# A change to a kernel

A Trainium2 kernel in raw Bass. Each change is traced through the code before it is run; then its result is given, and at the end why.

## The inputs

From the reference program:

~~~python
D_MODEL = 1024
BATCH = 1
SEQ = 256
DEPTH = 1
HEAD_DIM = 64
QBLOCK = 128
EPS = 1e-5
SWA_HEADS = 8
SWA_KV_HEADS = 2
SWA_WINDOW = 128
DIFF_HEADS = 4
NSA_HEADS = 8
NSA_KV_HEADS = 2
CMP_BLOCK = 32
CMP_STRIDE = 16
CMP_HIDDEN = 256
SEL_BLOCK = 64
SEL_TOPN = 16
SEL_QCHUNK = 32
NSA_WINDOW = 512
BRANCH_WIDTH = 512
N_BRANCHES = 3
N_EXPERTS = 32
TOP_K = 4
D_EXPERT = D_MODEL
SWIGLU_LIMIT = 7.0
SWIGLU_ALPHA = 1.702
MOE_BLOCK = 128
A_Q = SWA_HEADS * HEAD_DIM
A_KV = SWA_KV_HEADS * HEAD_DIM
B_QK = DIFF_HEADS * 2 * HEAD_DIM
B_V = DIFF_HEADS * 2 * HEAD_DIM
C_Q = NSA_HEADS * HEAD_DIM
C_KV = NSA_KV_HEADS * HEAD_DIM
NSA_GATES = NSA_HEADS * 3
MERGE_GATES = N_BRANCHES * D_MODEL
IN_SPLITS = (A_Q, A_KV, A_KV, B_QK, B_QK, B_V, C_Q, C_KV, C_KV, C_KV, C_KV, C_KV, C_KV, NSA_GATES, MERGE_GATES)
IN_WIDTH = sum(IN_SPLITS)
DEPTH_2 = 2
GRID_W = 64
CTX_LEN = 256
N_MOD = 9
D_FF = 2816
NA_HEADS = 8
NA_HEAD_DIM = 64
NA_WIDTH = NA_HEADS * NA_HEAD_DIM
NA_KH = 8
NA_KW = 16
def setup_inputs(seed=0):
    out = dict(first_inputs(seed))
    for name, value in second_inputs(seed + 1).items():
        if name != "x":
            out[name + "_2"] = value
    return out
def setup_inputs(seed=0):
    import zlib
    import numpy as np
    out = dict(_drawn_inputs(seed))
    spreads = {}
    factors = {'b_in': 3.574,
     'sinks': 7.095,
     'diff_lambda': 5.343,
     'cmp_pos': 5.94,
     'cmp_b1': 8.0,
     'cmp_b2': 8.0,
     'router_b': 3.652,
     'exp_b1': 8.0,
     'exp_b2': 8.0,
     'mod_b_2': 3.183,
     'norm_g_2': 3.962,
     'na_rpb_2': 8.0,
     'final_g_2': 2.865}
    for name, (base, spread) in spreads.items():
        noise = np.random.default_rng([zlib.crc32(name.encode()), seed]).standard_normal(out[name].shape)
        drawn = base * np.exp(spread * noise) if base else spread * noise
        out[name] = jnp.asarray(drawn.astype(out[name].dtype))
    for name, factor in factors.items():
        out[name] = (out[name] * factor).astype(out[name].dtype)
    return out
~~~

## The kernel

This version passes the check below. Parts that the changes do not touch are left out, as marked.

~~~python
from contextlib import ExitStack
import numpy as np
import concourse.bass as bass
from concourse import mybir
ALU = mybir.AluOpType
ACT = mybir.ActivationFunctionType
F32 = mybir.dt.float32
F32R = mybir.dt.float32r
BF16 = mybir.dt.bfloat16
I32 = mybir.dt.int32
AX_X = mybir.AxisListType.X
P = 128
D = 1024
T = 256
DC = D // P
TB = T // P
EPS1, EPS2 = 1e-5, 1e-6
# ... lines 18 to 20 left out
NCMP = (T - 32) // 16 + 1
# ... lines 22 to 25 left out
N_MOD = 9
GRID_W, ROWS = 64, T // 64
# ... lines 28 to 36 left out
RING2, HIGHS = 8, 4
# ... lines 38 to 64 left out
ATT = [(kind, blk, g) for kind in ("swa", "slc", "win", "diff") for blk in range(TB) for g in range(2)]
NA_STEPS = [(blk, pair) for blk in range(TB) for pair in range(4)]
MODS = [(1, 0, g, 1) for g in range(6)] + [(2, layer, g, 2 if (layer, g) < (0, 5) else 1)
                                           for layer in range(2) for g in range(N_MOD)]
MOD_SUMS = 3
# ... lines 70 to 97 left out
        self.slots, self.stream = {}, []
# ... lines 99 to 101 left out
        self.place, self.landing, self.before = [], [], []
        self.since_mods = 0
        self.holder, self.times, self.places = {}, {}, RING1
        self.split_at, self.split_no = [], {}
# ... lines 106 to 115 left out
    def unit(self, name, n=1):
        self.units[name] = self.n_units
        self.n_units += n
    def load(self, name, sources):
        self.slots[name] = len(self.stream)
        self.stream += sources
    def gemm(self, name, tensor, index, k_chunks, col0, cols, n_units, mods_every=0, mods_end=0, split=False):
        self.unit(name, n_units)
        self.slots[name] = []
        before = self.n_mod_slots
        for k in range(0, k_chunks, 2):
            self.slots[name].append(len(self.stream))
            if k + 2 < k_chunks:
                self.n_slot_signals += 1
                self.released[len(self.stream)] = ("slots", self.n_slot_signals)
            else:
                self.released[len(self.stream)] = ("units", self.n_units)
            if split:
                self.split_no[len(self.stream)] = len(self.split_at)
                self.split_at.append(len(self.stream))
            self.stream.append((tensor, index, k, 2, col0, cols))
            self.since_mods += 1
            if self.n_mod_slots < 4 * mods_end and self.since_mods >= mods_every:
                self.mod_slots(1)
                self.since_mods = 0
        self.mods_after[name] = [n for n in range(len(MODS)) if before < 4 * n + 4 <= self.n_mod_slots]
        for n in self.mods_after[name]:
            self.unit(mod_unit(n))
    def piece(self, name, z):
        self.unit(name)
        self.slots[name] = len(self.stream)
# ... lines 147 to 156 left out
def make_plan():
# ... lines 158 to 162 left out
    for n, (c0, nc_) in enumerate(Z_PASSES):
# ... lines 164 to 217 left out
        p.released[len(p.stream) - OVER_SLOTS + j] = (kind, base + n)
    p.placed()
# ... lines 220 to 226 stand in the diff
            p.since_mods = -2
        for ab in range(2):
            for n, (c0, nc_) in enumerate(FFN_PASSES):
                p.gemm(f"ffn{e}_{'ab'[ab]}{n}", "ffn_w13", f, DC, ab * FF + c0 * P, nc_ * P, 2,
# ... lines 231 to 268 left out
    return buffers, earlier
MOD_BUFFERS, MOD_BUFFER_BEFORE = mod_buffers()
# ... lines 271 to 281 stand in the diff
    def done(self, ins):
        ins.then_inc(self.sem, 1)
        self.n += 1
    def settle(self):
        self.eng.wait_ge(self.sem, self.n if self.turn is None else self.turn * self.per_turn + self.n)
    def link(self, ins):
        self.done(ins)
        self.settle()
    def enter(self, turn, per_turn):
        self.turn, self.per_turn, self.first = turn, per_turn, self.n
# ... lines 292 to 294 left out
def build(nc, ins, out):
    with ExitStack() as ctx:
# ... lines 297 to 299 left out
        def sem(name):
            if name not in sems:
                sems[name] = ctx.enter_context(nc.semaphore(name))
            return sems[name]
# ... lines 304 to 309 left out
        xT = sb("xT", [P, DC, T])
        hT_at = -(-nc.sbuf_base // 32) * 32
        hT = sb("hT", [P, DC, T])
        rstd = sb("rstd", [P, 2, T])
        cs = sb("cs", [P, DC])
        cs2 = sb("cs2", [P, DC, 2])
        mod1 = sb("mod1", [P, 6, DC])
        mod2 = sb("mod2", [P, 2, N_MOD, DC, 2])
        mod_sums = sb("mod_sums", [P, MOD_SUMS, D])
        stats = sb("stats", [P, 4, len(ATT), 4])
        small = sb("small", [P, 704])
# ... lines 321 to 325 left out
        def vec(name, *dims):
            at, width = VEC_AT[name]
            v = vecs[:, at:at + width]
            return v
# ... lines 330 to 332 left out
        ident, ones, before = const("ident"), const("ones"), const("before")
# ... lines 334 to 354 left out
        merged = area(13312, DC, T)
        merge_tmp = area(15360, 4, T)
        cT = area(0, DC, T)
        acc = area(2048, DC, T)
# ... lines 359 to 372 left out
        rpb = area(15360, TB * 8, T)
# ... lines 374 to 376 left out
        cat = area(7168, DC, T)
# ... lines 378 to 395 left out
        h_low = sb_at("h_low", [P, DC, T], F32R, hT_at)
        h_high = sb_at("h_high", [P, DC, T], F32R, arena_at + 4 * 2048)
# ... lines 398 to 400 left out
        slots_used = sem("slots_used")
        psum_full = sem("psum_full")
        psum_free = [sem(f"psum_free{i}") for i in range(4)]
        dve_steps = sem("dve_steps")
        def unit(u):
            return psum[:, u % 4, :]
        def open_unit(pe, u, turn=None, per_turn=0, free=None):
            n = u // 4
            if turn is not None:
                pe.wait_ge((free or psum_free)[u % 4], turn * (per_turn // 4) + n)
            elif n:
                pe.wait_ge((free or psum_free)[u % 4], n)
        def await_unit(eng, u, turn=None, per_turn=0, full=None):
            eng.wait_ge(full or psum_full, u + 1 if turn is None else turn * per_turn + (u + 1))
        def await_freed(eng, u, turn=None, per_turn=0, free=None):
            n = u // 4 + 1
            eng.wait_ge((free or psum_free)[u % 4], n if turn is None else turn * (per_turn // 4) + n)
        def await_slot(pe, s):
            pe.wait_ge(landed[PLAN.place[s]], 16 * PLAN.landing[s])
        def await_release(eng, s):
            kind, n = PLAN.released[s]
            eng.wait_ge({"slots": slots_used, "units": psum_full, "mods": sem("mod_slots_used")}[kind], n)
        def slot_ap(s, rows=2, cols=D):
            return ring[:, PLAN.place[s], 0:rows * cols].rearrange("p (k n) -> p k n", k=rows)
        def high_ap(m, cols):
            return w_high[:, m % HIGHS, 0:2 * cols].rearrange("p (k n) -> p k n", k=2)
        def low_ap(s, cols):
# ... lines 428 to 434 stand in the diff
            return v.rearrange("p b (k n) -> p b k n", k=per_bank)
        def banked(ap, per_bank):
            return ap.rearrange("p (b k) n -> p b k n", k=per_bank)
        def source(entry):
            name, index, k0, rows, c0, cols = entry
# ... lines 440 to 457 left out
            def unit(self, name):
                return psum[:, self.place(name), :]
            def await_unit(self, eng, name):
                eng.wait_ge(self.full, self.full_base + (self.number(name) + 1))
            def await_freed(self, eng, name):
                eng.wait_ge(self.free[self.place(name)], self.free_base[self.place(name)] + (self.use(name) + 1))
            def open_unit(self, eng, name):
                eng.wait_ge(self.free[self.place(name)], self.free_base[self.place(name)] + self.use(name))
            def free_unit(self, ins_, name):
                ins_.then_inc(self.free[self.place(name)], 1)
# ... lines 468 to 473 left out
            def await_slot(self, eng, j):
                place = PLAN.place[PLAN.moe_slot + j]
                times = j // RING2 + 1 if self.x else PLAN.landing[PLAN.moe_slot + j]
                eng.wait_ge((landed_x if self.x else landed)[place],
                            self.turn * (16 * TURN_SLOTS // RING2) + 16 * times)
        def over_turn(expert=None):
            c = first_turn(PAIRS, (expert,))
            c.units, c.places = OVER_UNITS, OVER_PLACES
            return c
# ... lines 483 to 491 left out
        def load_pair(sp, c, before_turn=None, slots=range(TURN_SLOTS)):
# ... lines 493 to 518 left out
        def _(sp):
# ... lines 520 to 525 left out
            sp.dma_start(xT[:, :, :], ins["xT"].rearrange("(k p) t -> p k t", p=P)).then_inc(sem("x_landed"), 16)
            stream(0, PLAN.moe_slot)
            def before_first(j):
                if PLAN.before[PLAN.moe_slot + j] is not None:
                    await_release(sp, PLAN.before[PLAN.moe_slot + j])
# ... lines 531 to 533 left out
            load_pair(sp, over_turn(busiest_expert(sp)), None, OVER_AT)
            with sp.If(many(sp) > CAP):
                sp.wait_ge(psum_full, PLAN.after_moe)
# ... lines 537 to 545 stand in the diff
            mask = const("col_mask")[:, None, :].broadcast_to([P, TB * 8 * ROWS, GRID_W])
            view = area(15360, TB * 8 * ROWS, GRID_W)
            pool.tensor_tensor(view, view, mask, ALU.add).then_inc(sem("rpb_masked"), 1)
            pool.wait_ge(sem("x_ready"), 7)
# ... lines 550 to 552 left out
        def _(act):
            act.dma_start(vecs[:, :], ins["vecs"]).then_inc(sem("vecs_landed"), 16)
            act.dma_start(consts[:, :], ins["consts"]).then_inc(sem("consts_landed"), 16)
            act.wait_ge(sem("vecs_landed"), 16)
            act.activation(cs[:, :], vec("c"), ACT.Silu).then_inc(sem("cond_ready"), 1)
# ... lines 558 to 569 stand in the diff
            norm(0, xT[:, :, :], hT[:, :, :])
            act.wait_ge(sem("lambda_dots"), 1)
            act.activation(small[:, 412:414], small[:, 410:412], ACT.Exp).then_inc(sem("lambda_exp"), 1)
            await_unit(act, U[mod_unit(1)])
            act.dma_start(alibi_full, ins["alibi_full"]).then_inc(sem("alibi_landed"), 16)
            act.dma_start(alibi_near, ins["alibi_near"]).then_inc(sem("alibi_landed"), 16)
# ... lines 576 to 581 left out
            def piece(name, z, dst):
                u = U[name]
                await_unit(act, u)
                for j in range(2):
                    last = act.activation(dst[:, j, :], unit(u)[:, j * T:(j + 1) * T], ACT.Identity,
                                          bias=vec("b_in")[:, z + j:z + j + 1])
# ... lines 588 to 611 left out
            def exps(s):
# ... lines 613 to 616 left out
                for j in range(4):
                    src = unit(u)[:, j * T:j * T + kw]
                    last = act.activation(probs[:, s % 2, j * T:j * T + kw], src, ACT.Exp,
                                          bias=stats[:, 1, s, j:j + 1], accum_out=stats[:, 2, s, j:j + 1])
# ... lines 621 to 623 left out
            def turned(s):
                kind, blk, g = ATT[s]
# ... lines 626 to 637 left out
            for b in range(3):
                await_freed(act, U[f"mpiece{4 * b + 3}"])
                some = gm[:, b * DC:(b + 1) * DC, :]
                act.activation(some, some, ACT.Sigmoid).then_inc(sem("merge_gates"), 1)
            act.wait_ge(sem("subln_mean"), 1)
            act.activation(small[:, 400:408], small[:, 400:408], ACT.Sqrt).then_inc(sem("subln_root"), 1)
            for b in range(3):
                u = U["branch_turn"] + b
# ... lines 646 to 655 stand in the diff
                act.activation(h_nat_high[:, n, :], unit(u)[:, :], ACT.Copy).then_inc(sem("h_nat_high_ready"), 1)
            route = small[:, 0:448]
            for b in range(TB):
                act.wait_ge(sem("top_ready"), b + 1)
                act.activation(route[:, 128 + 32 * b:160 + 32 * b], route[:, 36 * b:36 * b + 32], ACT.Exp,
                               bias=route[:, 88 + b:89 + b]).then_inc(sem("route_exp"), 1)
            u = U["gate_turn"]
            await_unit(act, u)
            act.activation(gateT[0:N_EXPERTS, :], unit(u)[0:N_EXPERTS, 0:T], ACT.Copy).then_inc(psum_free[u % 4], 1)
# ... lines 665 to 729 left out
            with act.If(many(act) > CAP):
                act.wait_ge(psum_full, PLAN.after_moe)
                def before_pairs(r):
                    for half in range(2):
                        act.wait_ge(full_x, r * ROUND_UNITS + (TURN_UNITS + half + 1))
# ... lines 735 to 747 stand in the diff
                    m = highs[0]
                    s = PLAN.split_at[m]
                    cols = PLAN.stream[s][5]
                    if m < HIGHS:
                        await_release(act, moe_end - HIGHS + m)
                    else:
                        await_release(act, PLAN.split_at[m - HIGHS])
                    await_slot(act, s)
# ... lines 756 to 765 stand in the diff
                    high_parts(ahead_of(name))
                    for half in range(2):
# ... lines 768 to 773 left out
                for n, (c0, nc_) in enumerate(FFN_PASSES):
                    name = f"ffn{e}_b{n}"
                    high_parts(ahead_of(name))
                    for half in range(2):
# ... lines 778 to 780 left out
                        act.activation(m_high[:, c:c + k, :], hm[:, c:c + k, :], ACT.Copy).then_inc(
                            sem("m_high_ready"), 1)
# ... lines 783 to 792 stand in the diff
                split_h(4)
            def norm_tokens():
                norm(5, xT[:, :, :], hT[:, :, :])
# ... lines 796 to 807 left out
            act.wait_ge(sem("x_ready"), 4)
# ... lines 809 to 821 left out
            def na_exps(s):
# ... lines 823 to 826 left out
                for j in range(2):
                    last = act.activation(na_probs[:, j, :], unit(u)[:, 512 * j:512 * j + 512], ACT.Exp,
                                          bias=stats[:, 1, s, j:j + 1], accum_out=stats[:, 2, s, j:j + 1])
# ... lines 830 to 852 left out
            norm(10, xT[:, :, :], hT[:, :, :])
            split_h(10)
            ffn(4)
# ... lines 856 to 885 stand in the diff
                    s = slots[k // 2]
                    wh, wl = high_ap(PLAN.split_no[s], n_chunks * P), low_ap(s, n_chunks * P)
                    for j in range(4 * half, min(4 * half + 4, n_chunks)):
                        dst = unit(u0 + half)[:, (j % 4) * T:(j % 4 + 1) * T]
                        cols = slice(j * P, (j + 1) * P)
                        first, last = k == 0 and j % 2 == 0, k == k_chunks - 1
                        pe.matmul(dst, wh[:, k % 2, cols], high[:, k, :], start=first, stop=False,
                                  skip_group_check=True)
                        pe.matmul(dst, wh[:, k % 2, cols], low[:, k, :], start=False, stop=False,
                                  skip_group_check=True)
                        mm = pe.matmul(dst, wl[:, k % 2, cols], high[:, k, :], start=False, stop=last,
                                       skip_group_check=True)
                    if last:
                        mm.then_inc(psum_full, 1)
                    if half == 1 and k % 2 == 1 and not last:
                        mm.then_inc(slots_used, 1)
                def await_parts(k):
                    if k % 2 == 0:
                        pe.wait_ge(sem("w_split"), PLAN.split_no[slots[k // 2]] + 1)
                        if parts_ready:
                            parts_ready(k)
                for half in range(2):
                    open_unit(pe, u0 + half)
                together = k_chunks - 4 if halves_last else k_chunks
# ... lines 910 to 919 left out
                return lambda k: pe.wait_ge(sem("h_parts"), H_PARTS * (n - 3) + k // 2 + 1)
            def mod_sum(n):
# ... lines 922 to 930 left out
                mm.then_inc(psum_full, 1)
            def mod_sums_of(name):
                for n in PLAN.mods_after[name]:
                    mod_sum(n)
            def norm(n, squares):
# ... lines 936 to 944 stand in the diff
            pe.wait_ge(sem("consts_landed"), 16)
            norm(0, hT)
            mod_sum(0)
            mod_sum(1)
            def first_parts(k):
                if k < DC - 2:
                    pe.wait_ge(sem("h0_parts"), k // 2 + 1)
                else:
                    pe.wait_ge(sem("h_ready"), 1)
# ... lines 954 to 1082 left out
            for br in range(3):
# ... lines 1084 to 1089 left out
                mm.then_inc(psum_full, 1)
            for br in range(3):
                await_freed(pe, U["branch_turn"] + br)
# ... lines 1093 to 1109 stand in the diff
                for k in range(DC):
                    mm = pe.matmul(unit(u)[:, b * N_EXPERTS:(b + 1) * N_EXPERTS], hT[:, k, b * P:(b + 1) * P],
                                   rw[:, k, :], start=(k == 0), stop=(k == DC - 1))
            mm.then_inc(psum_full, 1)
# ... lines 1114 to 1256 left out
            pe.sem_inc(psum_full, U["norm2"] - PLAN.after_moe)
            for q in range(4):
                if MOE_USES[q] < max(MOE_USES):
                    pe.sem_inc(psum_free[q], max(MOE_USES) - MOE_USES[q])
            norm(2, hT)
            def ffn(e, normed, norm_between=None):
# ... lines 1263 to 1267 left out
                if norm_between is not None:
                    norm(norm_between, hT)
# ... lines 1270 to 1276 stand in the diff
            split_gemm("even_vu", DC, DC, h_high, h_low)
            norm(6, hT)
            split_gemm("even_ctx", DC, DC, h_high, h_low, after_norm(6))
# ... lines 1280 to 1321 left out
            for s in range(len(NA_STEPS)):
                if s + 1 < len(NA_STEPS):
                    na_scores(s + 1)
                blk, pair = NA_STEPS[s]
# ... lines 1326 to 1341 left out
                mm.then_inc(psum_full, 1)
# ... lines 1343 to 1345 left out
            for c in range(4):
                for b in range(TB):
                    mm = pe.transpose(unit(u)[:, c * T + b * P:c * T + (b + 1) * P], na_o[:, b, c * P:(c + 1) * P],
                                      ident)
# ... lines 1350 to 1356 stand in the diff
            norm(9, hT)
# ... lines 1358 to 1364 stand in the diff
        @block.vector
        def _(dve):
            steps = Steps(dve, dve_steps)
# ... lines 1368 to 1372 left out
            def free(ins_, u):
                ins_.then_inc(psum_free[u % 4], 1)
# ... lines 1375 to 1380 left out
            def mod_slot(i):
                n, pair = divmod(i, 4)
                block_, layer, g, conds = MODS[n]
# ... lines 1384 to 1430 left out
            def root(n, eps):
                u = U[f"norm{n}"]
                await_unit(dve, u)
                free(dve.tensor_scalar(rstd[:, 0, :], unit(u)[:, 0:T], 1.0 / D, eps, ALU.mult, ALU.add), u)
                dve.wait_ge(sem("root_ready"), n + 1)
# ... lines 1436 to 1462 stand in the diff
            for i in range(4):
                mod_slot(i)
            root(0, EPS1)
# ... lines 1466 to 1469 left out
            dve.tensor_reduce(small[:, 410:412], lp[:, 0::2, :], AX_X, ALU.add).then_inc(sem("lambda_dots"), 1)
# ... lines 1471 to 1627 left out
            for br in range(3):
                mods_of(f"branch{br}")
                for half in range(2):
                    u = U[f"branch{br}"] + half
                    gate = gm[:, br * DC + 4 * half:br * DC + 4 * half + 4, :]
                    dst = merged[:, 4 * half:4 * half + 4, :]
# ... lines 1634 to 1646 left out
            def add_to(dst, u0, gate):
                for k in range(DC):
                    u = u0 + k // 4
                    if k % 4 == 0:
                        await_unit(dve, u)
                    last = dve.scalar_tensor_tensor(dst[:, k, :], unit(u)[:, (k % 4) * T:(k % 4 + 1) * T],
# ... lines 1653 to 1658 stand in the diff
            norm(1, xT[:, :, :], hT[:, :, :], mod1[:, 4, :], mod1[:, 3, :], EPS1)
            E = N_EXPERTS
# ... lines 1661 to 1744 left out
            def low(c, *slots):
                for j in slots:
                    dve.wait_ge(sem("expert_high_ready" + c.x), c.turn * TURN_SLOTS + (j + 1))
# ... lines 1748 to 1753 stand in the diff
                def biased(dst, name, e, chunk):
                    bias = vecs[:, bass.ds(c.experts[e] * (2 * DC) + (b1 + chunk), DC)]
# ... lines 1756 to 1763 left out
                def up_half(e):
# ... lines 1765 to 1769 left out
                    dve.tensor_tensor(hid[e][:, :, 1, :], ub, hid[e][:, :, 0, :].bitcast(F32), ALU.subtract).then_inc(
                        sem("expert_hidden" + c.x), 1)
                    dve.wait_ge(sem("expert_hidden" + c.x), c.turn * 2 + (e + 1))
                def add_result():
                    for half in range(2):
                        name = "result" + "b" * half
                        c.await_unit(dve, name)
                        dst = acc[:, 4 * half:4 * half + 4, :]
# ... lines 1778 to 1790 stand in the diff
                low(c, 11, 12, 13, 14, 15)
                up_half(0)
# ... lines 1793 to 1800 left out
                add_result()
            low(first_turn(0), 0, 1, 2)
            with dve.Fori(0, PAIRS) as i:
# ... lines 1804 to 1814 stand in the diff
                def before_pairs(r):
                    dve.tensor_scalar(place2[:, :, 0:E], place2[:, :, 0:E], -float(CAP), None, ALU.add).then_inc(
# ... lines 1817 to 1820 left out
                def later(c, last=False):
                    steps_x.n = 0
# ... lines 1823 to 1834 stand in the diff
            lows, mods_done, at = [0], [4 * L1_MODS], [moe_end]
            def low_parts(until):
                for s in range(at[0], until):
                    if s in PLAN.split_no:
                        m, cols = PLAN.split_no[s], PLAN.stream[s][5]
                        dve.wait_ge(sem("w_high_ready"), m + 1)
                        dve.tensor_tensor(low_ap(s, cols), slot_ap(s, 2, cols), high_ap(m, cols).bitcast(F32),
                                          ALU.subtract).then_inc(sem("w_split"), 1)
                    elif mods_done[0] < len(PLAN.mod_at) and PLAN.mod_at[mods_done[0]] == s:
                        mod_slot(mods_done[0])
                        mods_done[0] += 1
                at[0] = max(at[0], until)
# ... lines 1847 to 1849 left out
            def ffn(e, layer, which, between=None):
# ... lines 1851 to 1854 left out
                for n, (c0, nc_) in enumerate(FFN_PASSES):
                    low_parts(ahead_of(f"ffn{e}_b{n}"))
                    for half in range(2):
                        k = min(4, nc_ - 4 * half)
                        u = U[f"ffn{e}_b{n}"] + half
                        dst = hm[:, c0 + 4 * half:c0 + 4 * half + k, :]
# ... lines 1861 to 1863 left out
                    for half in range(2):
# ... lines 1865 to 1867 left out
                        dve.tensor_tensor(m_low[:, c:c + k, :], hm[:, c:c + k, :],
                                          m_high[:, c:c + k, :].bitcast(F32), ALU.subtract).then_inc(
                            sem("ffn_hidden"), 1)
                    modulations_of(f"ffn{e}_b{n}")
                if between:
                    between()
# ... lines 1874 to 1882 stand in the diff
            low_parts(ahead_of("even_vu"))
            norm2(6, 0, 1, 1)
            low_parts(ahead_of("even_ctx"))
# ... lines 1886 to 1892 left out
            def na_soft(s):
                blk, pair = NA_STEPS[s]
# ... lines 1895 to 1903 left out
            for s in range(len(NA_STEPS)):
                if s + 1 < len(NA_STEPS):
                    na_soft(s + 1)
                blk, pair = NA_STEPS[s]
# ... lines 1908 to 1944 left out
                dve.tensor_tensor(y, y, conv_b[:, 2 * part:2 * part + 2, :], ALU.mult).then_inc(sem("conv_ready"), 1)
# ... lines 1946 to 2004 left out
    vec = {
        "c": cols(a["c"]), "mod_b": cols(a["mod_b"]), "norm1": cols(a["norm1_g"]), "norm2": cols(a["norm2_g"]),
        "b_in": cols(mixer_columns(a["b_in"])), "final1": cols(a["final_g"]),
        "exp_b1": cols(a["exp_b1"]),
        "cmp_pos": cols(a["cmp_pos"]), "cmp_b1": cols(a["cmp_b1"]),
        "cmp_b2k": np.concatenate([a["cmp_b2"][0, 0]] * 2)[:, None], "cmp_b2v": rows(a["cmp_b2"][0, 1]),
# ... lines 2011 to 2021 left out
    first = GRID_W - 1 - np.arange(GRID_W)
    rpb = np.stack([padded[:, :, f:f + GRID_W] for f in first]).reshape(GRID_W, 8, 15 * GRID_W)
# ... lines 2024 to 2036 left out
    ins = {}
    for name, v in arrays.items():
        arrays[name] = v = np.ascontiguousarray(v)
        ins[name] = nc.dram_tensor(f"in_{name}", v.shape, mybir.dt.from_np(v.dtype), kind="ExternalInput").ap()
# ... lines 2041 to 2044 left out
~~~

## The check

Each version is built for the chip and then run in the instruction-level simulator with its race detector on. The run must end, and the outputs must be finite and agree with the reference within bounds. A version can fail by a data race, a semaphore race, a deadlock, NaN or inf, wrong values, a read of memory that it has not written, or a refusal by the build. The simulator fills memory that was never written with NaN and refuses most reads of bytes that still belong to an earlier tile. The race detector takes semaphore waits and drains, with what follows from them, as order. Queue order serves between TensorE's matmuls and transposes, except in the row-tile case below; on another engine it does not order a compute instruction's write after an earlier compute instruction's read, whatever the distance. It also counts as data races, when nothing orders them, two engines on one PSUM bank and 32-partition quadrant, reads included; two matmuls from different row tiles of one tiling mode into one bank and quadrant; and two Pool instructions in which different Q7 cores both read or both write the same 16 partitions, the cores being counted from each operand's start partition. A wait on an engine's compute instruction covers its earlier compute instructions. Most reads of SBUF or PSUM bytes last written under another tensor's name are refused, padding included.

## Change 1, to the kernel above

~~~diff
--- before.py
+++ after.py
@@ -220,7 +220,6 @@
     p.after_moe = p.n_units
     p.n_units = p.moe_unit + 4 * max(MOE_USES)
     p.unit("norm2")
-    p.unit("norm3")
     for e, (f, _) in enumerate(FFNS):
         if e >= 2:
             p.unit(f"norm{(7, 8, 10)[e - 2]}")
@@ -271,11 +270,17 @@
 PLAN = make_plan()
 U = PLAN.units
 N_NORMS = 12
-NORM_AFTER = {5: "ffn0_out", 7: "even_out", 8: "ffn2_out", 9: "ffn3_out", 10: "conv_out", 11: "ffn4_out"}
-PLAIN_NORMS = (0, 1, 2, N_NORMS - 1)
+NORM_AFTER = {1: "w_out", 5: "ffn0_out", 7: "even_out", 8: "ffn2_out", 9: "ffn3_out", 10: "conv_out",
+              11: "ffn4_out"}
+ADDS = ["w_out", "ffn0_out", "ffn1_out", "even_out", "ffn2_out", "ffn3_out", "conv_out", "ffn4_out"]
+NORM_SHIFT = {4: (0, 0, 1), 5: (0, 1, 0), 6: (0, 1, 1), 7: (0, 2, 0), 8: (1, 0, 0), 9: (1, 1, 0), 10: (1, 2, 0),
+              3: (0, 0, 0)}
 H_PARTS = 4
+BOUNDARY = 2
+def in_parts(n):
+    return n in NORM_AFTER or n == 2
 def squares_before(n):
-    return sum(2 if m in NORM_AFTER else 1 for m in range(n))
+    return sum(4 if in_parts(m) else m != 3 for m in range(n))
 class Steps:
     def __init__(self, eng, sem):
         self.eng, self.sem, self.n, self.per_turn, self.turn, self.first = eng, sem, 0, 0, None, 0
@@ -428,7 +433,7 @@
             return w_low[:, PLAN.place[s], 0:2 * cols].rearrange("p (k n) -> p k n", k=2)
         def ahead_of(name):
             last = PLAN.slots[name][-1]
-            later = [s for s in PLAN.split_at if s > last][:HIGHS]
+            later = [s for s in PLAN.split_at if s > last][:BOUNDARY if name in NORM_AFTER.values() else HIGHS]
             return (later[-1] if later else last) + 1
         def four_chunks(bank_pair, per_bank, cols):
             v = bank_pair.rearrange("p (b n) -> p b n", b=2)[:, :, 0:per_bank * cols]
@@ -537,9 +542,12 @@
                 rounds_loop(sp, None, lambda c, last=False: load_pair(sp, c))
                 sp.wait_ge(full_x, TURN_UNITS + ROUND_UNITS * (ROUNDS - 1))
             stream(moe_end, len(PLAN.stream))
-            sp.wait_ge(sem("h_ready"), len(PLAIN_NORMS))
-            sp.dma_start(out.rearrange("(k p) t -> p k t", p=P), hT[:, :, :]).then_inc(sem("stored"), 16)
-            sp.wait_ge(sem("stored"), 16)
+            for part in range(H_PARTS):
+                two = slice(2 * part, 2 * part + 2)
+                sp.wait_ge(sem("y_parts"), part + 1)
+                sp.dma_start(out.rearrange("(k p) t -> p k t", p=P)[:, two, :], hT[:, two, :]).then_inc(
+                    sem("stored"), 16)
+            sp.wait_ge(sem("stored"), 16 * H_PARTS)
         @block.gpsimd
         def _(pool):
             pool.wait_ge(sem("rpb_landed"), 16 * ROWS)
@@ -558,12 +566,18 @@
             act.activation(cs2[:, :, :], vec("cond2").rearrange("p (k s) -> p k s", s=2), ACT.Silu).then_inc(
                 sem("cond_ready"), 1)
             def norm(n, src, squares):
-                halves = [(slice(0, 4), 0), (slice(4, 8), 1)] if n in NORM_AFTER else [(slice(0, DC), None)]
-                for chunks_, half in halves:
-                    if half is not None:
-                        await_freed(act, U[NORM_AFTER[n]] + half)
-                    act.activation(squares[:, chunks_, :], src[:, chunks_, :], ACT.Square).then_inc(
-                        sem("squares_ready"), 1)
+                if n in NORM_AFTER:
+                    name = NORM_AFTER[n]
+                    for part in range(4):
+                        two = slice(2 * part, 2 * part + 2)
+                        if part % 2 == 0:
+                            act.wait_ge(sem("x_chunks"), 2 * ADDS.index(name) + part // 2 + 1)
+                        else:
+                            await_freed(act, U[name] + part // 2)
+                        act.activation(squares[:, two, :], src[:, two, :], ACT.Square).then_inc(
+                            sem("squares_ready"), 1)
+                else:
+                    act.activation(squares, src, ACT.Square).then_inc(sem("squares_ready"), 1)
                 await_freed(act, U[f"norm{n}"])
                 act.activation(rstd[:, 1, :], rstd[:, 0, :], ACT.Sqrt).then_inc(sem("root_ready"), 1)
             act.wait_ge(sem("x_landed"), 16)
@@ -646,10 +660,16 @@
                 await_unit(act, u)
                 act.activation(oT[:, 4 * b:4 * b + 4, :], unit(u).rearrange("p (c t) -> p c t", c=4),
                                ACT.Copy).then_inc(psum_free[u % 4], 1)
+            norm(1, xT[:, :, :], hT[:, :, :])
             act.wait_ge(sem("x_ready"), 1)
             act.dma_start(cT, ins["ctxT"].rearrange("(k p) t -> p k t", p=P)).then_inc(sem("ctx_landed"), 16)
             act.dma_start(b2_rows[0:N_EXPERTS, :], ins["exp_b2"]).then_inc(sem("b2_landed"), 16)
-            norm(1, xT[:, :, :], hT[:, :, :])
+            for k in range(DC):
+                if k % 2 == 0:
+                    act.wait_ge(sem("h1_whole"), k // 2 + 1)
+                last = act.activation(hT[:, k, :], hT[:, k, :], ACT.Identity, bias=mod1[:, 3, k:k + 1])
+                if k % 2 == 1:
+                    last.then_inc(sem("h1_parts"), 1)
             for n in range(2):
                 u = U["h_turn"] + n
                 await_unit(act, u)
@@ -735,13 +755,15 @@
                         gathered(half, psum[:, 2 + half, :], "_x")
                     high(x_turn(r, 0), 0, 1, 2)
                 rounds_loop(act, before_pairs, experts)
-            act.wait_ge(sem("x_ready"), 2)
-            for r in range(ROWS):
-                half, blk = r % 2, r // 2
-                act.dma_start(rpb[64 * half:64 * half + 64, 8 * blk:8 * blk + 8, :],
-                              ins["rpb"][:, :, (7 - r) * GRID_W:(7 - r + ROWS) * GRID_W]).then_inc(
-                    sem("rpb_landed"), 16)
-            norm(2, xT[:, :, :], hT[:, :, :])
+                act.wait_ge(sem("x_final"), 1)
+            for part in range(4):
+                two = slice(2 * part, 2 * part + 2)
+                if part % 2 == 0:
+                    over_turn().await_freed(act, "result" + "b" * (part // 2))
+                act.activation(hT[:, two, :], xT[:, two, :], ACT.Square).then_inc(sem("squares_ready"), 1)
+            act.wait_ge(sem("both_sums"), 1)
+            act.activation(rstd[:, 1, :], rstd[:, 0, :], ACT.Sqrt).then_inc(sem("root_ready"), 1)
+            act.activation(small[:, T:2 * T], small[:, 0:T], ACT.Sqrt).then_inc(sem("root_ready"), 1)
             highs = [0]
             def high_parts(until):
                 while highs[0] < len(PLAN.split_at) and PLAN.split_at[highs[0]] < until:
@@ -756,10 +778,14 @@
                     act.activation(high_ap(m, cols), slot_ap(s, 2, cols), ACT.Copy).then_inc(sem("w_high_ready"), 1)
                     highs[0] += 1
             def split_h(n):
-                for part in range(H_PARTS):
-                    act.wait_ge(sem("h_whole"), H_PARTS * (n - 3) + part + 1)
-                    act.activation(h_high[:, 2 * part:2 * part + 2, :], hT[:, 2 * part:2 * part + 2, :],
-                                   ACT.Copy).then_inc(sem("h_high_ready"), 1)
+                layer, which, t = NORM_SHIFT[n]
+                for k in range(DC):
+                    if k % 2 == 0:
+                        act.wait_ge(sem("h_whole"), H_PARTS * (n - 3) + k // 2 + 1)
+                    last = act.activation(h_high[:, k, :], hT[:, k, :], ACT.Identity,
+                                          bias=mod2[:, layer, 3 * which, k, t:t + 1])
+                    if k % 2 == 1:
+                        last.then_inc(sem("h_high_ready"), 1)
             def ffn(e, before_out=None):
                 for n, (c0, nc_) in enumerate(FFN_PASSES):
                     name = f"ffn{e}_a{n}"
@@ -783,10 +809,14 @@
                 if before_out:
                     before_out()
                 high_parts(ahead_of(f"ffn{e}_out"))
-            high_parts(PLAN.split_at[HIGHS])
-            act.wait_ge(sem("h_ready"), 3)
-            norm(3, xT[:, :, :], hT[:, :, :])
+            high_parts(PLAN.split_at[BOUNDARY])
             split_h(3)
+            act.wait_ge(sem("x_ready"), 2)
+            for r in range(ROWS):
+                half, blk = r % 2, r // 2
+                act.dma_start(rpb[64 * half:64 * half + 64, 8 * blk:8 * blk + 8, :],
+                              ins["rpb"][:, :, (7 - r) * GRID_W:(7 - r + ROWS) * GRID_W]).then_inc(
+                    sem("rpb_landed"), 16)
             def norm_ctx():
                 act.wait_ge(sem("ctx_landed"), 16)
                 norm(4, cT, hT[:, :, :])
@@ -856,30 +886,37 @@
             norm(11, xT[:, :, :], hT[:, :, :])
         @block.tensor
         def _(pe):
-            def gemm(name, k_chunks, n_chunks, operands, parts_ready=None):
+            def gemm(name, k_chunks, n_chunks, operands, parts_ready=None, halves_last=False):
                 slots, u0 = PLAN.slots[name], U[name]
                 n_units = sum(-(-n // 4) for _, _, n in operands)
                 for u in range(n_units):
                     open_unit(pe, u0 + u)
-                for k in range(k_chunks):
-                    s = slots[k // 2]
-                    if parts_ready and k % 2 == 0:
-                        parts_ready(k)
+                (rhs, c0, n), = operands
+                def products(k, js):
+                    w = slot_ap(slots[k // 2], 2, n_chunks * P)
+                    for j in js:
+                        mm = pe.matmul(unit(u0 + j // 4)[:, (j % 4) * T:(j % 4 + 1) * T],
+                                       w[:, k % 2, (c0 + j) * P:(c0 + j + 1) * P], rhs(k),
+                                       start=(k == 0 and j % 2 == 0), stop=(k == k_chunks - 1),
+                                       skip_group_check=True)
+                        if k == k_chunks - 1 and (j % 4 == 3 or j == n - 1):
+                            mm.then_inc(psum_full, 1)
+                    if k % 2 == 1 and k != k_chunks - 1 and js[-1] == n - 1:
+                        mm.then_inc(slots_used, 1)
+                def await_parts(k):
                     if k % 2 == 0:
-                        await_slot(pe, s)
-                    w = slot_ap(s, 2, n_chunks * P)
-                    u = u0
-                    for rhs, c0, n in operands:
-                        for j in range(n):
-                            mm = pe.matmul(unit(u + j // 4)[:, (j % 4) * T:(j % 4 + 1) * T],
-                                           w[:, k % 2, (c0 + j) * P:(c0 + j + 1) * P], rhs(k),
-                                           start=(k == 0 and j % 2 == 0), stop=(k == k_chunks - 1),
-                                           skip_group_check=True)
-                            if k == k_chunks - 1 and (j % 4 == 3 or j == n - 1):
-                                mm.then_inc(psum_full, 1)
-                        u += -(-n // 4)
-                    if k % 2 == 1 and k != k_chunks - 1:
-                        mm.then_inc(slots_used, 1)
+                        if parts_ready:
+                            parts_ready(k)
+                        await_slot(pe, slots[k // 2])
+                together = k_chunks - 4 if halves_last else k_chunks
+                for k in range(together):
+                    await_parts(k)
+                    products(k, range(n))
+                for half in range(2):
+                    for k in range(together, k_chunks):
+                        if half == 0:
+                            await_parts(k)
+                        products(k, range(4 * half, 4 * half + 4))
             def split_gemm(name, k_chunks, n_chunks, high, low, parts_ready=None, halves_last=False):
                 slots, u0 = PLAN.slots[name], U[name]
                 def products(k, half):
@@ -936,9 +973,12 @@
                 u = U[f"norm{n}"]
                 open_unit(pe, u)
                 for k in range(DC):
-                    if k == 0 or (k == 4 and n in NORM_AFTER):
-                        pe.wait_ge(sem("squares_ready"), squares_before(n) + k // 4 + 1)
+                    if k % 2 == 0 and (k == 0 or in_parts(n)):
+                        pe.wait_ge(sem("squares_ready"), squares_before(n) + k // 2 + 1)
                     mm = pe.matmul(unit(u)[:, 0:T], ones, squares[:, k, :], start=(k == 0), stop=(k == DC - 1))
+                    if n == 2:
+                        mm = pe.matmul(unit(u)[:, 512:512 + T], mod_sums[:, 0, k * P:(k + 1) * P], squares[:, k, :],
+                                       start=(k == 0), stop=(k == DC - 1))
                 mm.then_inc(psum_full, 1)
             def h_rhs(k):
                 return hT[:, k, :]
@@ -1093,17 +1133,19 @@
                 gemm(f"branch{br}", 4, DC, [(lambda k, br=br: oT[:, 4 * br + k, :], 0, DC)])
                 mod_sums_of(f"branch{br}")
             pe.wait_ge(sem("merged_ready"), 1)
-            gemm("w_out", DC, DC, [(lambda k: merged[:, k, :], 0, DC)])
+            gemm("w_out", DC, DC, [(lambda k: merged[:, k, :], 0, DC)], halves_last=True)
             mod_sums_of("w_out")
             norm(1, hT)
-            pe.wait_ge(sem("h_ready"), 2)
+            rw = vec("router_w").rearrange("p (k e) -> p k e", k=DC)
             for b in range(TB):
-                u = U["h_turn"] + b
-                open_unit(pe, u)
-                for k in range(DC):
-                    mm = pe.transpose(unit(u)[:, k * P:(k + 1) * P], hT[:, k, b * P:(b + 1) * P], ident)
-                mm.then_inc(psum_full, 1)
-            rw = vec("router_w").rearrange("p (k e) -> p k e", k=DC)
+                open_unit(pe, U["h_turn"] + b)
+            for k in range(DC):
+                if k % 2 == 0:
+                    pe.wait_ge(sem("h1_parts"), k // 2 + 1)
+                for b in range(TB):
+                    mm = pe.transpose(unit(U["h_turn"] + b)[:, k * P:(k + 1) * P], hT[:, k, b * P:(b + 1) * P], ident)
+                    if k == DC - 1:
+                        mm.then_inc(psum_full, 1)
             u = U["logits"]
             open_unit(pe, u)
             for b in range(TB):
@@ -1270,7 +1312,6 @@
                 split_gemm(f"ffn{e}_out", FC, DC, m_high, m_low,
                            lambda k: pe.wait_ge(sem("ffn_hidden"), 6 * e + k // 4 + 1), halves_last=True)
                 mod_sums_of(f"ffn{e}_out")
-            norm(3, hT)
             ffn(0, 3, 4)
             ffn(1, 4, 5)
             split_gemm("even_qk", DC, DC, h_high, h_low, after_norm(5))
@@ -1350,7 +1391,7 @@
             mm.then_inc(psum_full, 1)
             await_freed(pe, u)
             await_freed(pe, U["pool_out"])
-            gemm("even_out", DC, DC, [(lambda k: cat[:, k, :], 0, DC)])
+            gemm("even_out", DC, DC, [(lambda k: cat[:, k, :], 0, DC)], halves_last=True)
             for e in (2, 3):
                 norm(5 + e, hT)
                 ffn(e, 5 + e)
@@ -1358,7 +1399,7 @@
             for n in range(3):
                 split_gemm(f"conv{n}", DC, DC, h_high, h_low, after_norm(9) if n == 0 else None)
             gemm("conv_out", DC, DC, [(lambda k: conv_y[:, k, :], 0, DC)],
-                 lambda k: pe.wait_ge(sem("conv_ready"), k // 2 + 1))
+                 lambda k: pe.wait_ge(sem("conv_ready"), k // 2 + 1), halves_last=True)
             norm(10, hT)
             ffn(4, 10)
             norm(11, hT)
@@ -1436,27 +1477,25 @@
                 link(dve.reciprocal(rstd[:, 0, :], rstd[:, 1, :]))
             def norm(n, src, dst, scale, shift, eps):
                 root(n, eps)
-                def scaled(first, n_chunks):
-                    some = slice(first, first + n_chunks)
-                    link(dve.tensor_tensor(dst[:, some, :], src[:, some, :],
-                                           rstd[:, 0:1, :].broadcast_to([P, n_chunks, T]), ALU.mult))
-                    for k in range(first, first + n_chunks):
-                        if shift is None:
-                            last = dve.tensor_scalar(dst[:, k, :], dst[:, k, :], scale[:, k:k + 1], None, ALU.mult)
-                        else:
-                            last = dve.tensor_scalar(dst[:, k, :], dst[:, k, :], scale[:, k:k + 1], shift[:, k:k + 1],
-                                                     ALU.mult, ALU.add)
+                parts(n, src, dst, scale, shift)
+            def parts(n, src, dst, scale, shift):
+                def scaled(part):
+                    for k in (2 * part, 2 * part + 1):
+                        last = dve.scalar_tensor_tensor(dst[:, k, :], src[:, k, :], scale[:, k:k + 1], rstd[:, 0, :],
+                                                        ALU.mult, ALU.mult)
                     return last
                 def low_part(part):
-                    two = slice(2 * part, 2 * part + 2)
                     dve.wait_ge(sem("h_high_ready"), H_PARTS * (n - 3) + part + 1)
-                    dve.tensor_tensor(h_low[:, two, :], dst[:, two, :], h_high[:, two, :].bitcast(F32),
-                                      ALU.subtract).then_inc(sem("h_parts"), 1)
-                if n in PLAIN_NORMS:
-                    scaled(0, DC).then_inc(sem("h_ready"), 1)
+                    for k in (2 * part, 2 * part + 1):
+                        last = dve.scalar_tensor_tensor(h_low[:, k, :], dst[:, k, :], shift[:, k:k + 1],
+                                                        h_high[:, k, :].bitcast(F32), ALU.add, ALU.subtract)
+                    last.then_inc(sem("h_parts"), 1)
+                if n in (1, N_NORMS - 1):
+                    for part in range(H_PARTS):
+                        scaled(part).then_inc(sem("h1_whole" if n == 1 else "y_parts"), 1)
                     return
                 for part in range(H_PARTS):
-                    scaled(2 * part, 2).then_inc(sem("h_whole"), 1)
+                    scaled(part).then_inc(sem("h_whole"), 1)
                     if part:
                         low_part(part - 1)
                 low_part(H_PARTS - 1)
@@ -1653,6 +1692,8 @@
                                                     gate[:, k:k + 1], dst[:, k, :], ALU.mult, ALU.add)
                     if k == 3:
                         free(last, u)
+                    elif k % 4 == 1:
+                        last.then_inc(sem("x_chunks"), 1)
                 return last, u
             mods_of("w_out")
             finish(*add_to(xT, U["w_out"], mod1[:, 2, :]), "x_ready")
@@ -1748,6 +1789,11 @@
                     dve.tensor_tensor(low_ap(PLAN.moe_slot + j, D), slot_ap(PLAN.moe_slot + j),
                                       high_ap(j, D).bitcast(F32), ALU.subtract).then_inc(
                         sem("expert_split" + c.x), 1)
+            def acc_to_x(done):
+                for k in range(DC):
+                    last = dve.scalar_tensor_tensor(xT[:, k, :], acc[:, k, :], mod1[:, 5, k:k + 1], xT[:, k, :],
+                                                    ALU.mult, ALU.add)
+                done(last)
             def experts(c, steps, last=False, over=False):
                 gb, ub, glu = moe_buf("gate", DC), moe_buf("up", DC), moe_buf("glu", DC)
                 b1 = VEC_AT["exp_b1"][0]
@@ -1778,13 +1824,23 @@
                         c.free_unit(dve.tensor_tensor(dst, c.unit(name).rearrange("p (k t) -> p k t", k=4), dst,
                                                       ALU.add), name)
                         c.await_freed(dve, name)
+                def add_over():
+                    acc_to_x(steps.link)
+                    for k in range(DC):
+                        name = "result" + "b" * (k // 4)
+                        if k % 4 == 0:
+                            c.await_unit(dve, name)
+                        last = dve.scalar_tensor_tensor(xT[:, k, :], c.unit(name)[:, (k % 4) * T:(k % 4 + 1) * T],
+                                                        mod1[:, 5, k:k + 1], xT[:, k, :], ALU.mult, ALU.add)
+                        if k % 4 == 3:
+                            c.free_unit(last, name)
                 if over:
                     low(c, 3, 4, 5, 6, 7)
                     gate_half(0)
                     low(c, 8, 9)
                     up_half(0)
                     low(c, 10, 11)
-                    add_result()
+                    add_over()
                     return
                 low(c, 3, 4, 5, 6, 7, 8, 9, 10)
                 gate_half(0)
@@ -1804,11 +1860,20 @@
                 steps.enter(i, 6)
                 experts(first_turn(i), steps)
                 steps.leave(PAIRS)
+            for k in range(DC):
+                gain = vec("final1")[:, k:k + 1]
+                last = dve.tensor_scalar(mod_sums[:, 0, k * P:(k + 1) * P], ones, gain, gain, ALU.mult, ALU.mult)
+            link(last)
+            link(dve.tensor_scalar(mod_sums[:, 0, :], mod_sums[:, 0, :], 1.0 / D, None, ALU.mult))
             experts(over_turn(busiest_expert(dve)), steps, over=True)
             with dve.If(many(dve) > CAP):
                 for q in range(4):
                     dve.sem_inc(free_x[q], 1)
                 steps_x = Steps(dve, sem("dve_steps_x"))
+                for name in ("result", "resultb"):
+                    over_turn().await_freed(dve, name)
+                dve.memset(acc, 0.0).then_inc(sem("acc_cleared"), 1)
+                dve.wait_ge(sem("acc_cleared"), 1)
                 dve.scalar_tensor_tensor(place2[:, :, 0:E], busiest[:, None, :].broadcast_to([P, TB, E]), -float(CAP),
                                          place2[:, :, 0:E], ALU.mult, ALU.add).then_inc(sem("busiest_shifted"), 1)
                 dve.wait_ge(sem("busiest_shifted"), 1)
@@ -1823,12 +1888,21 @@
                     steps_x.enter(c.turn, 6)
                     experts(c, steps_x, last)
                 rounds_loop(dve, before_pairs, later)
-            for k in range(DC):
-                last = dve.scalar_tensor_tensor(xT[:, k, :], acc[:, k, :], mod1[:, 5, k:k + 1], xT[:, k, :],
-                                                ALU.mult, ALU.add)
-            last.then_inc(sem("x_ready"), 1)
-            dve.wait_ge(sem("x_ready"), 2)
-            norm(2, xT[:, :, :], xT[:, :, :], vec("final1"), None, EPS1)
+                acc_to_x(lambda last: last.then_inc(sem("x_final"), 1))
+                dve.wait_ge(sem("x_final"), 1)
+            for name in ("result", "resultb"):
+                over_turn().await_freed(dve, name)
+            dve.sem_inc(sem("x_ready"), 1)
+            gain3 = small[:, 696:696 + DC]
+            link(dve.tensor_tensor(gain3, vec("final1"), mod2[:, 0, 1, :, 0], ALU.mult))
+            u = U["norm2"]
+            await_unit(dve, u)
+            link(dve.tensor_scalar(small[:, 0:T], unit(u)[:, 0:T], 1.0 / D, EPS1, ALU.mult, ALU.add))
+            free(dve.scalar_tensor_tensor(rstd[:, 0, :], small[:, 0:T], EPS2, unit(u)[:, 512:512 + T], ALU.mult, ALU.add), u)
+            await_freed(dve, u)
+            dve.sem_inc(sem("both_sums"), 1)
+            dve.wait_ge(sem("root_ready"), 3)
+            link(dve.reciprocal(rstd[:, 0, :], rstd[:, 1, :]))
             def norm2(n, layer, which, t=0):
                 norm(n, (xT[:, :, :], cT)[t], hT[:, :, :], mod2[:, layer, 3 * which + 1, :, t],
                      mod2[:, layer, 3 * which, :, t], EPS2)
@@ -1874,9 +1948,13 @@
                 low_parts(ahead_of(f"ffn{e}_out"))
                 finish(*add_to((xT, cT)[t], U[f"ffn{e}_out"], mod2[:, layer, 3 * which + 2, :, t]), "x_ready")
                 modulations_of(f"ffn{e}_out")
-            dve.wait_ge(sem("h_ready"), 3)
-            low_parts(PLAN.split_at[HIGHS - 1] + 1)
-            norm2(3, 0, 0)
+            parts(3, xT, hT, gain3, mod2[:, 0, 0, :, 0])
+            dve.wait_ge(sem("root_ready"), 4)
+            link(dve.reciprocal(small[:, 0:T], small[:, T:2 * T]))
+            for k in range(DC):
+                last = dve.scalar_tensor_tensor(xT[:, k, :], xT[:, k, :], vec("final1")[:, k:k + 1], small[:, 0:T],
+                                                ALU.mult, ALU.mult)
+            link(last)
             ffn(0, 0, 0, lambda: norm2(4, 0, 0, 1))
             ffn(1, 0, 0, lambda: norm2(5, 0, 1))
             low_parts(ahead_of("even_qk"))
~~~

### Trace

1. The hunks, in order.
 - Plan: unit `norm3` goes; `NORM_AFTER` gains 1; `ADDS`, `NORM_SHIFT`, `BOUNDARY=2` and a new `squares_before` appear.
 - `ahead_of` uses 2 at norm boundaries.
 - SP: output leaves in four DMAs on `y_parts`.
 - ACT: norm squares in four parts on `x_chunks` and frees; norm 1 moves before the `x_ready` wait; the shift is added on ACT (`h1_parts`, `h_high`); post-MoE squares and two roots; the rpb DMAs move later.
 - PE: `gemm` rewritten with `halves_last`; norm 2 has a second product in columns 512:768; `norm(3)` goes; transposes interleave.
 - DVE: `parts`, `x_chunks`, `acc_to_x`, `add_over`, gain matrix in `mod_sums[:,0]`, acc cleared in the If, fused norm 2/3, xT scaled at the end.

2. Counts of `squares_ready`. Norm 0 gives 1, norm 1 gives 4, norm 2 gives 4 (the open-coded loop), norm 3 none, norm 4 one. `squares_before(2)` = 5, so PE waits for 6, 7, 8, 9; `squares_before(4)` = 9, so it waits for 10. The increments match.

3. Counts of `root_ready`. Norm 0 reaches 1, norm 1 reaches 2, norm 2 reaches 3 and 4. Norm 4 waits for n+1 = 5 and its own root is the fifth. The two for one norm replace the one of the removed norm 3.

4. Can `x_chunks` admit a square too early? `add_to` increments at k=1 and k=5. For norm 1, part 0 waits for 1 (chunks 0,1), part 1 for the free at k=3, part 2 for 2 (chunks 4,5), part 3 for the second half's free. For norm 7, index 3 gives 7: w_out, ffn0_out and ffn1_out have given 6, so 7 is even_out's k=1. For norm 11, index 7 gives 15 and 16, the last two. All increments are DVE's, in order.

5. Norm 5 writes hT, whose bytes are also `h_low`, on a wait of 3 that ffn0_out already met. Could ffn1 still be reading `h_low`? `norm_tokens` sits in the `before_out` position, and the line passing it lies in a left-out part. The old waits there were also on ffn0_out's frees, so no order has been removed.

6. `gemm` with `halves_last`, 8 chunks: together = 4. k=0..3 cover j 0..7 with slot signals at k=1 and 3. Half 0 runs k=4..7 on j 0..3; `js[-1]` is 3, so no slot signal. Half 1 signals at k=5 only. That is three, as the plan counts; the last slot is released by units. `psum_full` rises for u0 then u0+1. `start` at k=0 on even j clears a bank once per pair of 256 columns, before the odd chunk. The single-operand unpacking is met by every printed call; other calls are left out.

7. Norm 1 chain: DVE `scaled` raises `h1_whole` to 1..4; ACT adds `mod1[:,3,k]` in place after k//2+1, then raises `h1_parts`; PE transposes after that. Logits follow the last wait on PE. Each two-chunk part has its completing increment on its second instruction, which covers the first. Whether anything left out still waits for `h_ready` 2 does not show.

8. Over turn: `acc_to_x(steps.link)` writes xT and settles; `add_over` then reads xT and the result unit, freeing at k=3 and 7. ACT's parts 0,1 wait for "result", 2,3 for "resultb", so each reads finished chunks. Could PE's `sem_inc(psum_free[q], ...)` meet those waits? The earlier `add_result` made DVE wait on exactly these two counts in the same over turn, with the same PE bumps behind it; place uses and PE's preceding waits are left out, and the changed lines add no bump.

9. Overflow branch: both result frees are awaited, acc is cleared with its own wait, the rounds add, then `acc_to_x` raises `x_final`. ACT waits for it inside the same If before squaring. Both engines take the branch on the same value, and the clear starts after acc's reads settled.

10. The gain matrix: `mod_sums[:,0]` gets ones·g·g, linked, then ·1/D, linked. PE's read follows `squares_ready`, which follows DVE's result frees, hence these writes. The next `mod_slot` write is in `low_parts`, after DVE has awaited `norm2`, so PE's read is over. Both products stay in a 1024-column unit, in separate banks, each with its own start.

11. Arithmetic. Let v = mean x² + EPS1 and S = mean g²x². Two norms give x·g·s/√v ÷ √(S/v+EPS2) = x·g·s/√(S+EPS2·v). The code forms v·EPS2+S, takes root and reciprocal, and uses gain3 = g·s. The final xT is x·g/√v from `small[:,T:2T]`. The shift enters both the high rounding and `(h+shift)-high`. Values hold. The fused instruction has one PSUM tensor input, which the Trainium skill's PSUM page permits.

12. Hazards around xT and hT. `parts(3)` reads xT; the final in-place scale comes after the wait for `h_high_ready` part 3, which followed `h_whole` 4, so those reads are done. ACT's squares of xT precede its roots, awaited at 3 and 4. `h_low` overwrites hT chunk by chunk after ACT's read is signalled. `h_high` lies on acc (element 2048), and ACT writes it after `h_whole`, later than DVE's acc reads.

13. `small` is 704 wide; gain3 ends at 704. Writing 0:256 and 256:512 follows the `norm2` unit. Whether a sequencer still reads a count there is in left-out lines; none printed does.

14. Deadlock with BOUNDARY: ACT makes high parts 0 and 1, then `split_h(3)`, then awaits `x_ready` 2, raised by DVE before `both_sums`. DVE's `parts(3)` needs only `h_high_ready`. PE needs `w_split` 1, produced by `low_parts` in `ffn(0)` after the xT scale, with nothing in between depending on PE. At later boundaries both engines use the same `ahead_of`, and the next pass covers the rest. A mod slot after a gemm's last slot lies before the next split slot, so it is still reached.

15. Output: `y_parts` 1..4 release two chunks each, and the final wait is 64. Norm 11 takes the early return and never uses its None shift.

16. The riskiest new access is ACT squaring into hT while the second result half is still in work; its xT reads are closed by `over_turn().await_freed(act, "result" + "b" * (part // 2))`, and the printed lines show no reader of hT then. No printed fault remains; the doubt rests in left-out aliases and in `small`. The forecast is a pass.

Verdict before the run: it passes the check (chance of passing: 72 in 100).

### Result

The version passed the check. It also gave the right result on a Trainium2 chip.

## Why change 1 passed

A near version failed with a data race:

~~~text
RaceCondition: Single-core race (core 0)
READ(mod_sums) without proper synchronization with prior op WRITE(mod_sums) which is DVE instruction #1191, but this READ is only synchronized with DVE instructions through #1190.
Prior Instruction I-17516 : DVE TensorScalarPtr out=[dt.float32@mod_sums_set:[[3072, 128], [1, 128]]] in=[dt.float32@consts_set+128:[[704, 128], [1, 128]], dt.float32@vecs_set+125:[[2694, 128], [1, 1]], dt.float32@vecs_set+125:[[2694, 128], [1, 1]]] op0=AluOpType.mult reverse0=False op1=AluOpType.mult reverse1=False apply_transpose=False is_tensor_scalar_addr=False is_scalar_tensor_tensor=False is_tensor_tensor_scan=False negate_second_output=False 
[cut]
~~~

From that version to this one:

~~~diff
--- before.py
+++ after.py
@@ -1863,5 +1863,6 @@
             for k in range(DC):
                 gain = vec("final1")[:, k:k + 1]
-                dve.tensor_scalar(mod_sums[:, 0, k * P:(k + 1) * P], ones, gain, gain, ALU.mult, ALU.mult)
+                last = dve.tensor_scalar(mod_sums[:, 0, k * P:(k + 1) * P], ones, gain, gain, ALU.mult, ALU.mult)
+            link(last)
             link(dve.tensor_scalar(mod_sums[:, 0, :], mod_sums[:, 0, :], 1.0 / D, None, ALU.mult))
             experts(over_turn(busiest_expert(dve)), steps, over=True)
~~~

The new gain matrix is the place most easily broken. Eight `tensor_scalar` instructions fill `mod_sums[:, 0, ...]`, and the next VectorE instruction reads all 1024 columns in place to multiply by `1.0 / D`. Issue order on VectorE does not make that read safe. The Trainium skill's VectorE page states that the DRAIN does not protect a same-engine read after a write, and the message applies the same rule.

`last = dve.tensor_scalar(...)` followed by `link(last)` increments the step semaphore on the eighth write and waits for it. A wait on an engine's compute instruction covers its earlier compute instructions, so all eight are closed. The near version lacks exactly these lines. Its message names a write of `mod_sums_set` at offset 0, 128 wide, multiplying `ones` by the gain twice: the k = 0 fill, #1191, with the reader synchronized only through #1190. The reader is not named; likely it is the in-place scale.

The second `link` closes the scale itself. TensorE reads the matrix after waiting on `squares_ready`; ScalarE raises that after `over_turn().await_freed(...)`, whose frees VectorE issues in `add_over`, after both links. What the near version would do on a chip was not run.

The trace in hindsight. The forecast was right. Step 10 decided it: it noted both links on the matrix and the path from the result frees through `squares_ready` to TensorE. It closed the same-engine read with the single word "linked", without naming it as the danger, and step 16 called ScalarE's squares the riskiest access instead. The recounts hold: waits of 6 to 9 and 10 on `squares_ready`, 5 on `root_ready`, three slot signals, and 704 as the end of `small`. Steps 5, 6, 7, 8 and 13 rested partly on left-out lines. The pass settles for the checker the doubts on `h_ready`, the free counts and the use of `small`; the right result on the chip agrees for that run.

To carry over. When a change builds a table with a loop of VectorE writes and the next VectorE instruction reads the whole table, check that the loop's last write is signalled and waited for; a wait after the reader does not cover it.
